# A change to a kernel

A Trainium2 kernel in Tile. Each change is traced through the code before it is run; then its result is given, and at the end why.

## The inputs

From the reference program:

~~~python
D_MODEL = 1024
BATCH = 1
SEQ = 256
DEPTH = 2
EPS = 1e-6
D_FF = -(-8 * D_MODEL // (3 * 256)) * 256
POOL_WINDOWS = (2, 4, 8, 16)
POOL_WIDTH = D_MODEL // 2
POOL_GROUP = POOL_WIDTH // len(POOL_WINDOWS)
HGRN_HEADS = 4
HGRN_DK = 128
HGRN_DV = (D_MODEL // 2) // HGRN_HEADS
HGRN_CHUNK = 64
HGRN_KW = HGRN_HEADS * HGRN_DK
HGRN_VW = HGRN_HEADS * HGRN_DV
HYB_IN = POOL_WIDTH + 2 * HGRN_KW + 2 * HGRN_VW
HYB_OUT = POOL_WIDTH + HGRN_VW
DIL_GROUPS = ((128, 1), (512, 4), (2048, 16))
ATT_HEADS_PER_GROUP = 8
ATT_HEAD_DIM = 64
ATT_GROUP_WIDTH = ATT_HEADS_PER_GROUP * ATT_HEAD_DIM
N_ATT_HEADS = len(DIL_GROUPS) * ATT_HEADS_PER_GROUP
ATT_QKV = 3 * len(DIL_GROUPS) * ATT_GROUP_WIDTH
ATT_OUT = ATT_GROUP_WIDTH
REL_BUCKETS = 32
REL_MAX_DIST = 2048
N_HYB = (DEPTH + 1) // 2
N_ATT = DEPTH // 2
D_MIX = D_MODEL
FOX_HEADS = 8
FOX_HEAD_DIM = 64
FOX_WIDTH = FOX_HEADS * FOX_HEAD_DIM
Q_BLOCK = 128
S5_WIDTH = D_MIX - FOX_WIDTH
S5_GROUP = 16
S5_STATE = 64
def setup_inputs(seed=0):
    out = dict(first_inputs(seed))
    for name, value in second_inputs(seed + 1).items():
        if name != "x":
            out[name + "_2"] = value
    return out
def setup_inputs(seed=0):
    import zlib
    import numpy as np
    out = dict(_drawn_inputs(seed))
    spreads = {}
    factors = {'s5_a_re_2': 64.0,
     's5_a_im_2': 33.464,
     's5_log_dt_2': 41.136,
     's5_b_re_2': 40.496,
     's5_b_im_2': 38.424,
     's5_c_re_2': 51.176,
     's5_c_im_2': 43.112,
     's5_b_glu_2': 52.529,
     'mlstm_conv_b_2': 27.375,
     'mlstm_i_bias_2': 36.987,
     'moe_b_group_2': 22.079,
     'moe_b_expert_2': 26.955}
    for name, (base, spread) in spreads.items():
        noise = np.random.default_rng([zlib.crc32(name.encode()), seed]).standard_normal(out[name].shape)
        drawn = base * np.exp(spread * noise) if base else spread * noise
        out[name] = jnp.asarray(drawn.astype(out[name].dtype))
    for name, factor in factors.items():
        out[name] = (out[name] * factor).astype(out[name].dtype)
    return out
~~~

## The kernel

This version passes the check below. Parts that the changes do not touch are left out, as marked.

~~~python
import math
from contextlib import ExitStack
import numpy as np
import concourse.bass as bass
import concourse.tile as tile
from concourse import mybir
F32 = mybir.dt.float32
F32R = mybir.dt.float32r
BF = mybir.dt.bfloat16
U32 = mybir.dt.uint32
I32 = mybir.dt.int32
AF = mybir.ActivationFunctionType
# ... lines 13 to 16 left out
D = 1024
# ... lines 18 to 23 left out
UNIT = 1024
# ... lines 25 to 73 left out
    P = np.zeros((128, 4, 3, 128), np.float32)
# ... lines 75 to 96 left out
    I = {k: _f32(v) for k, v in inputs.items()}
# ... lines 98 to 124 left out
    qk = w[:, 0:2].transpose(0, 3, 2, 1, 4).reshape(1024, 4 * 3 * 2 * 128)
# ... lines 126 to 164 left out
    qk = od[:, :2048].reshape(1024, 2, 8, 128).transpose(0, 2, 1, 3).reshape(1024, 2048)
# ... lines 166 to 193 left out
class K:
    def __init__(self, tc, a, out, ctx):
        self.tc, self.nc, self.a, self.out = tc, tc.nc, a, out
        nc = self.nc
        E = ctx.enter_context
        self.con = E(tc.tile_pool(name="con", bufs=1))
        self.rawp = E(tc.tile_pool(name="raw", bufs=6))
        self.spl = E(tc.tile_pool(name="spl", bufs=5))
        self.res = E(tc.tile_pool(name="res", bufs=1))
        self.sm = E(tc.tile_pool(name="sm", bufs=2))
        self.tmp = E(tc.tile_pool(name="tmp", bufs=2))
# ... lines 205 to 213 left out
        cm = self.con.tile([128, 640], F32, name="cm")
# ... lines 215 to 221 left out
        self.f40 = self.con.tile([40, 128], F32, name="f40")
# ... lines 223 to 234 left out
        st = ExitStack()
# ... lines 236 to 238 left out
    def nm(self, s):
        self.n += 1
        return f"{s}_{self.n}"
    def raw(self, name, i):
        t = self.rawp.tile([128, UNIT], F32, tag="raw", name=self.nm("raw"))
# ... lines 244 to 269 left out
        hi = pool.tile([128, UNIT], F32R, tag="whi", name=self.nm("whi"))
        lo = pool.tile([128, UNIT], F32R, tag="wlo", name=self.nm("wlo"))
# ... lines 272 to 295 left out
        if st in (1, 3):
# ... lines 297 to 317 left out
    def proj_b(self, act, name, u0, nk, ps, first=False):
# ... lines 319 to 352 left out
    def proj_a2(self, act, name, u, ps=None):
# ... lines 354 to 360 left out
        w = self.rawp.tile([128, 256], F32, tag="raw", name=self.nm("swr"))
        nc.sync.dma_start(out=w.rearrange("p (k n) -> p k n", k=8), in_=self.a[wname])
        wh = self.spl.tile([128, 256], F32R, tag="whi", name=self.nm("swh"))
        wl = self.spl.tile([128, 256], F32R, tag="wlo", name=self.nm("swl"))
# ... lines 365 to 370 left out
        ps = self.psw(nm_)
# ... lines 372 to 382 left out
    def rows40(self, src):
        V = self.nc.vector
        s = self.sm.tile([40, 128], F32R, tag="s8", name=self.nm("s8"))
        V.tensor_copy(s, src)
        V.tensor_tensor(self.f40[32:40, :], src[32:40, :], s[32:40, :].bitcast(F32), op=ALU.subtract)
        V.tensor_copy(s[32:40, :], self.f40[32:40, :])
        return s
# ... lines 390 to 399 left out
            u = self.tmp.tile([128, D], F32, tag="big", name=self.nm("xa"), bufs=2)
# ... lines 401 to 408 left out
        for _ in self.modulation(i, (0,), True):
# ... lines 410 to 412 left out
        for _ in range(self.AHEAD + 1):
# ... lines 414 to 422 left out
    def evac_feat(self, act, t, q, ps):
# ... lines 424 to 427 left out
        ts = slice(t * 128, (t + 1) * 128)
# ... lines 429 to 431 left out
    def feat(self, act, t, src, r, s8):
        nc = self.nc
        if r is not None:
            dg = self.tmp.tile([128, 128], F32, tag="diag", name=self.nm("diag"))
            nc.vector.tensor_scalar(dg, self.ident, r, None, op0=ALU.mult)
        for q in range(2):
            ps = self.psw("tf")
            if r is not None:
                nc.tensor.matmul(ps, s8, self.shift_of(q), start=True, stop=False)
            for kk in range(4):
                k = q * 4 + kk
                o = ps[:, kk * 128:(kk + 1) * 128]
                if r is None:
                    nc.tensor.transpose(o, src[:, k * 128:(k + 1) * 128], self.ident)
                else:
                    nc.tensor.matmul(o, src[:, k * 128:(k + 1) * 128], dg, start=False, stop=(kk == 3))
            self.evac_feat(act, t, q, ps)
    SEED = float(0x5F3759DF - 2 ** 31)
    RS = 1024.0 / 27.0
    def rsqrt(self, v):
        V = self.nc.vector
        n = v.shape[-1]
        t = self.sm.tile([128, n], F32, tag=f"rs_s{n}", name=self.nm("rss"), bufs=4)
        y = self.sm.tile([128, n], F32, tag=f"rs_r{n}", name=self.nm("rsr"), bufs=4)
# ... lines 456 to 462 left out
        square()
# ... lines 464 to 470 stand in the diff
        v = self.sm.tile([128, n], F32, tag=f"rs_v{n}", name=self.nm("rsv"), bufs=4)
        self.nc.vector.tensor_scalar(v, ss, self.RS ** 2 * mul, self.RS ** 2 * eps, op0=ALU.mult, op1=ALU.add)
        return self.rsqrt(v)
    SQ = RS / D ** 0.5
    def rms_of(self, halves):
        nc = self.nc
        ss = self.sm.tile([128, 2], F32, tag="ss2", name=self.nm("ss2"), bufs=4)
        sq = self.tmp.tile([128, D], BF, tag="sq", name=self.nm("sq"), bufs=1)
        for n in range(2):
            nc.scalar.activation(sq[:, n * 512:(n + 1) * 512], halves[n], AF.Square, scale=self.SQ,
                                 accum_out=ss[:, n:n + 1])
# ... lines 482 to 484 left out
    def halves(self, x):
        return [x[:, 0:512], x[:, 512:1024]]
    def join(self, ps, i, nxt):
        nc = self.nc
        act = self.act_tiles()
        gp = self.mods[i][2]
        for t in range(2):
            x = self.x[t]
            u = self.tmp.tile([128, D], F32, tag="big", name=self.nm("pay"), bufs=2)
# ... lines 494 to 500 left out
            if nxt:
                s8, ab, _ = self.mods[i + 1]
# ... lines 503 to 518 left out
    def modulation(self, i, blocks=(1, 0, 2), both=False):
        nc = self.nc
        V = nc.vector
        m = self.mods.setdefault(i, [None, None, None])
        for b in blocks:
# ... lines 524 to 528 left out
            bias = self.sm.tile([64, 512], F32, tag="adab", name=self.nm("adab"))
# ... lines 530 to 532 left out
            acc = (self.res.tile([128, D], F32, tag="yh", name=self.nm("modp")) if both and b == 0 else
                   self.tmp.tile([128, D], F32, tag="modp", name=self.nm("modp"), bufs=1))
# ... lines 535 to 580 left out
    def ffn(self, act, l, hook=None):
        nc = self.nc
        ps = [[self.pso("fo") for n in range(2)] for t in range(2)]
        with self.tc.tile_pool(name=f"ff{l}", bufs=2) as P, self.tc.tile_pool(name=f"fx{l}", bufs=3) as X:
# ... lines 585 to 627 left out
    def down(self, ps, act, name, u, first, last, late=None):
# ... lines 629 to 631 left out
        def part(t):
            ts = slice(t * 128, t * 128 + 128)
            for n in range(2):
                c = slice(n * 512, n * 512 + 512)
                nc.tensor.matmul(ps[t][n], hh[:, ts], wh[:, c], start=first, stop=False)
                nc.tensor.matmul(ps[t][n], hh[:, ts], wl[:, c], start=False, stop=False)
            for n in range(2):
                c = slice(n * 512, n * 512 + 512)
                nc.tensor.matmul(ps[t][n], hl[:, ts], wh[:, c], start=False, stop=last)
# ... lines 641 to 651 left out
    def out_proj(self, ps, yact, name, ks, nk, hold=HOLD):
        yh, yl = yact
# ... lines 654 to 659 left out
        yh = self.res.tile([128, 8, 256], F32R, tag="yh", name=self.nm("yh"))
        yl = self.res.tile([128, 8, 256], F32R, tag="yl", name=self.nm("yl"))
# ... lines 662 to 687 left out
    def hybrid(self, act):
        nc, tc, a = self.nc, self.tc, self.a
        with tc.tile_pool(name="hy", bufs=1) as P:
# ... lines 691 to 700 left out
                Mr = self.rawp.tile([128, i1 - i0, 128], F32, tag="raw", name=self.nm("raw"))
# ... lines 702 to 840 left out
                sq = self.tmp.tile([128, D], BF, tag="sq", name=self.nm("sq"), bufs=1)
# ... lines 842 to 868 left out
        ps = self.psw("arb")
# ... lines 870 to 874 left out
    def dilated(self, act):
        nc, tc, a = self.nc, self.tc, self.a
        with tc.tile_pool(name="at", bufs=1) as P:
# ... lines 878 to 898 left out
            for pr in range(4):
# ... lines 900 to 910 left out
                for hh in range(2):
                    slot = pr * 2 + hh
                    PT = P.tile([128, 2, 3, 256], F32, tag="apt", name=self.nm("apt"), bufs=2)
                    for t in range(2):
                        W = 128 * (t + 1)
                        ts = slice(t * 128, (t + 1) * 128)
# ... lines 917 to 955 left out
                nc.scalar.copy(yh[:, pr, :], po[:, 0:256])
                nc.vector.tensor_tensor(yl[:, pr, :], po[:, 0:256], yh[:, pr, :].bitcast(F32), op=ALU.subtract)
# ... lines 958 to 960 left out
    def ln_setup(self, i):
        nc = self.nc
        gr = self.res.tile([128, D], F32, tag="gp", name=self.nm("lngr"))
# ... lines 964 to 976 stand in the diff
        w = self.sm.tile([128, 8, 32], F32, tag="gwt", name=self.nm("gwt"), bufs=1)
        nc.sync.dma_start(out=w, in_=self.a["moe_gw"][l])
        g = self.sm.tile([128, 2, 20], F32, tag="gsb", name=self.nm("gsb"), bufs=1)
        nc.sync.dma_start(out=g[:, 1], in_=self.a["moe_gb"][l:l + 1, :].to_broadcast([128, 20]))
        if norm:
            c = self.sm.tile([128, 2, 8], F32, tag="gbc", name=self.nm("gbc"), bufs=1)
            nc.sync.dma_start(out=c, in_=self.a["ln_c"][2 * l])
            pb = self.psw("gb")
            for k in range(8):
                nc.tensor.matmul(pb[:, 20:40], c[:, 1, k:k + 1].to_broadcast([128, 128]), w[:, k, 0:20],
                                 start=(k == 0), stop=(k == 7))
            V.tensor_tensor(w, w, c[:, 0, :, None].to_broadcast([128, 8, 32]), op=ALU.mult)
            for k in range(8):
                nc.tensor.matmul(pb[:, 0:20], self.ones, w[:, k, 0:20], start=(k == 0), stop=(k == 7))
# ... lines 991 to 997 stand in the diff
            self.gx = self.res.tile([128, 8, 256], F32, tag="hTh", name=self.nm("zT"))
            self.gp = self.psw("gw")
        ts = slice(t * 128, t * 128 + 128)
        for q in range(2):
# ... lines 1002 to 1009 stand in the diff
        return o
    def logits(self):
# ... lines 1012 to 1021 stand in the diff
            s2 = self.sm.tile([128, 2], F32, tag="ss2", name=self.nm("ss2"), bufs=4)
            for n in range(2):
                c = slice(n * 512, (n + 1) * 512)
                V.scalar_tensor_tensor(z[:, c], x[:, c], DN_ALPHA, ps[t][n], op0=ALU.mult, op1=ALU.add,
                                       accum_out=s2[:, n:n + 1])
            mu = self.sm.tile([128, 1], F32, tag="mu", name=self.nm("mu"), bufs=4)
# ... lines 1028 to 1044 stand in the diff
            nc.scalar.activation(x[:, c], x[:, c], AF.Copy, scale=r)
# ... lines 1046 to 1058 stand in the diff
        for t in range(2):
# ... lines 1060 to 1076 stand in the diff
            V.tensor_scalar(mu, s2[:, 0:1], s2[:, 1:2], -1.0 / D, op0=ALU.add, op1=ALU.mult)
# ... lines 1078 to 1097 stand in the diff
        g = nc.gpsimd
        pr = P.tile([128, 3, 16], F32, name="s5p")
        nc.sync.dma_start(out=pr, in_=a["s5_p"])
        are, aim = pr[:, 0], pr[:, 1]
# ... lines 1102 to 1135 left out
        v.tensor_tensor(den, are, are, op=ALU.mult)
# ... lines 1137 to 1149 left out
        for q in range(4):
            js = slice(q * 4, q * 4 + 4)
            E = P.tile([128, 4, 2, 256], F32, tag="s5E", name=self.nm("s5E"), bufs=2)
# ... lines 1153 to 1180 left out
        c0 = self.rawp.tile([128, 2, 16, 32], F32, tag="raw", name=self.nm("raw"))
# ... lines 1182 to 1194 left out
    def even(self, act):
        nc, tc, a = self.nc, self.tc, self.a
        with tc.tile_pool(name="ev", bufs=1) as P:
            yact = self.y_tiles()
            yh, yl = yact
# ... lines 1200 to 1221 left out
            def state_space(jj):
                bt = self.rawp.tile([128, 4, 2, 128], F32, tag="raw", name=self.nm("raw"))
# ... lines 1224 to 1226 left out
                    tb = self.rawp.tile([128, 2, 2, 256], F32, tag="raw", name=self.nm("raw"))
# ... lines 1228 to 1230 left out
                for q in range(4):
# ... lines 1232 to 1238 left out
                    m = self.tmp.tile([128, 2, 2, 256], F32, tag="big", name=self.nm("em"), bufs=2)
# ... lines 1240 to 1252 left out
                    outs.append((j, oc, os_))
                py = self.psw("ey")
                terms = ((0, 0, 0), (0, 1, 2), (1, 0, 2), (1, 1, 1))
                for ti, (w, i, ci) in enumerate(terms):
                    for q, (j, oc, os_) in enumerate(outs):
                        nc.tensor.matmul(py[32 * q:32 * q + 32, 0:256], s5c[:, ci, j, :], (oc, os_)[w][:, i, :],
# ... lines 1259 to 1265 stand in the diff
                qT = P.tile([128, 256], F32, tag="eq", name=self.nm("eq"), bufs=2)
                kt = kz[pr % 2]
                p = self.proj_a2(act, "ev_qk", pr * 2, self.pso("eqk"))
                nc.scalar.activation(qT, p[:, 0:256], AF.Copy, scale=0.125)
                nc.scalar.copy(kt[0:64, 0, :], p[0:64, 256:512])
                nc.scalar.copy(kt[64:128, 1, :], p[64:128, 256:512])
                PTs = []
                for hh in range(2):
# ... lines 1274 to 1279 left out
                    for t in range(2):
                        W = 128 * (t + 1)
                        ts = slice(t * 128, (t + 1) * 128)
# ... lines 1283 to 1298 left out
                        nc.scalar.copy(PT[:, 0:t + 1, ts], pt[:, t * 128:t * 128 + W].rearrange("p (s t) -> p s t", t=128))
# ... lines 1300 to 1306 left out
                nc.scalar.copy(yh[:, pr, :], po[:, 0:256])
                nc.vector.tensor_tensor(yl[:, pr, :], po[:, 0:256], yh[:, pr, :].bitcast(F32), op=ALU.subtract)
# ... lines 1309 to 1315 stand in the diff
            for jj in range(1, 4):
# ... lines 1317 to 1319 left out
            self.split_act(yh[:, 4:8, :], yl[:, 4:8, :], yg)
            wl = [self.split("s5_glu", kk) for kk in range(2)]
            pgs = [self.psw("eg") for _ in range(2)]
            for n in range(4):
                o = pgs[n // 2][:, (n % 2) * 256:(n % 2) * 256 + 256]
                for k in range(4):
                    wh, wlo = wl[k // 2]
# ... lines 1327 to 1352 left out
        nc.scalar.activation(w, w, AF.Ln, bias=1.0)
        nc.vector.scalar_tensor_tensor(lf, z, 0.0, w, op0=ALU.min, op1=ALU.subtract)
        return pt
    def mlstm(self, act):
        nc, tc, a = self.nc, self.tc, self.a
        with tc.tile_pool(name="ml", bufs=1) as P:
            yact = self.y_tiles()
            yh, yl = yact
# ... lines 1361 to 1369 left out
            nc.scalar.copy(fT, pf)
            bb = P.tile([128, 16], F32, name="mbb")
            nc.sync.dma_start(out=bb, in_=a["od_bias"][0:1, :].to_broadcast([128, 16]))
# ... lines 1373 to 1375 left out
            nc.vector.tensor_tensor(li, pt[:, 0:64].rearrange("p (t h) -> p t h", t=2)[:, :, 0:8],
                                    bb[:, None, 0:8].to_broadcast([128, 2, 8]), op=ALU.add)
            pc = self.psw("mc")
            nc.tensor.matmul(pc[:8, 0:256], lf[:, 0, :], self.triu, start=True, stop=False)
# ... lines 1380 to 1390 stand in the diff
            for i in range(2):
                for t in range(2):
                    nc.tensor.transpose(pm[:, (i * 2 + t) * 8:(i * 2 + t) * 8 + 8], cm[:, i, t * 128:(t + 1) * 128],
# ... lines 1394 to 1399 left out
            nc.sync.dma_start(out=cv, in_=a["od_conv"])
# ... lines 1401 to 1407 stand in the diff
                    for tap in (2, 1, 0):
                        d = 3 - tap
                        nc.vector.scalar_tensor_tensor(qk[:, i, d:256], z[:, 0:256 - d], cv[:, hd, i, tap:tap + 1],
                                                       qk[:, i, d:256], op0=ALU.mult, op1=ALU.add)
                nc.scalar.activation(qs[:, hd], qk, AF.Silu)
            def scores(hd):
                sel = self.ident[0:8, hd:hd + 1].to_broadcast([8, 128])
# ... lines 1415 to 1417 left out
                for t in range(2):
                    W = 128 * (t + 1)
                    ts = slice(t * 128, (t + 1) * 128)
# ... lines 1421 to 1427 left out
                    nc.vector.scalar_tensor_tensor(dm, ps[:, cs], 128.0 ** -0.5, dm, op0=ALU.mult, op1=ALU.mult,
                                                   accum_out=den)
# ... lines 1430 to 1432 left out
                    rl = self.sm.tile([128, 1], F32, tag="arl", name=self.nm("mrl"))
# ... lines 1434 to 1437 left out
                    nc.scalar.copy(qs[:, hd, 0:t + 1, ts], pt[:, cs].rearrange("p (s t) -> p s t", t=128))
            self.moe_ahead(1)
            for hd in range(8):
                if hd == 4:
                    values(1, False)
# ... lines 1443 to 1449 stand in the diff
                    hd = 2 * u + hh
                    vs = slice(hd * 128, hd * 128 + 128)
# ... lines 1452 to 1458 stand in the diff
            self.out_proj(acc, yact, "od_out", range(8), 8, self.HOLD2)
            return acc
    def gating(self, lg, down, P):
# ... lines 1462 to 1464 left out
        def T(n, dt=F32):
            k[0] += 1
            return P.tile([128, 2, n], dt, name=f"gs{k[0]}")
# ... lines 1468 to 1496 left out
        def weights():
            d = T(4)
            v.tensor_tensor(d, g, mg.to_broadcast([128, 2, 4]), op=ALU.subtract)
            nc.scalar.activation(d, d, AF.Exp)
            gval = T(1)
            v.tensor_reduce(gval, d, axis=AX.X, op=ALU.add)
            v.reciprocal(gval, gval)
            d = T(16)
            v.tensor_tensor(d, e16, m1.to_broadcast(B16), op=ALU.subtract)
            nc.scalar.activation(d, d, AF.Exp)
            s = T(1)
            v.tensor_reduce(s, d, axis=AX.X, op=ALU.add)
            v.reciprocal(s, s)
            v.tensor_tensor(d, d, s.to_broadcast(B16), op=ALU.mult)
            v.tensor_tensor(d, d, mask, op=ALU.mult)
            v.tensor_reduce(s, d, axis=AX.X, op=ALU.add)
            v.reciprocal(s, s)
            v.tensor_tensor(s, s, gval, op=ALU.mult)
# ... lines 1515 to 1529 stand in the diff
    def moe_ahead(self, l):
        for e, i in self.moe_order()[:self.MP[l]] if self.hi > 5 + 2 * l else ():
            t = self.pre_pool.tile([128, UNIT], F32, tag="pre", name=self.nm("mw"), bufs=self.MP[l])
            self.nc.sync.dma_start(out=t, in_=self.a["moe_w"][l * 16 + e, i])
            self.pre.append(((e, i), t))
    def moe(self, lg, l):
        nc, tc, a = self.nc, self.tc, self.a
        V = nc.vector
        acc = self.acc_tiles()
# ... lines 1539 to 1547 stand in the diff
            def tile_of(kind):
                kw = {"bufs": bufs[kind]} if kind in bufs else {}
                return pools[kind].tile([128, UNIT], F32, tag=kind, name=self.nm("mw"), **kw)
            def place(left):
                while left < len(ring) and nf[0] >= len(ring) and ring[nf[0] % len(ring)] in ("pre", "mw"):
                    nf[0] += 1
                nf[0] += 1
                return tile_of(ring[(nf[0] - 1) % len(ring)])
            def fetch(n=1):
                for _ in range(n):
                    if not order:
                        return
                    e, i = order.pop(0)
                    t = place(len(order))
                    nc.sync.dma_start(out=t, in_=a["moe_w"][l * 16 + e, i])
                    fifo.append(((e, i), t))
            def get(e, i):
                k, t = fifo.pop(0)
                assert k == (e, i), (k, e, i)
                return t
            xh, xl = self.xact
            io = P.tile([128, 64], F32, name="io")
# ... lines 1570 to 1577 left out
            mask, weights = self.gating(lg, down, P)
# ... lines 1579 to 1581 left out
            nc.tensor.matmul(pr[:, 16:32], tri[:, 0:128], mask[:, 1, :], start=False, stop=True)
            for t in range(2):
# ... lines 1584 to 1590 stand in the diff
                V.scalar_tensor_tensor(rem, pr[:, 32:48], c, rem, op0=ALU.is_gt, op1=ALU.add)
            totf = P.tile([128, 1], F32, name="totf")
            V.tensor_reduce(totf, rem, axis=AX.X, op=ALU.add)
# ... lines 1594 to 1605 stand in the diff
                xT = self.res.tile([128, 8, 256], F32, tag=tag, name=self.nm("xT"))
                for q in range(4):
                    ps = self.psw("xg")
                    for kk in range(2):
                        ks = slice((q * 2 + kk) * 128, (q * 2 + kk) * 128 + 128)
                        o = ps[:, kk * 256:kk * 256 + 256]
                        for t in range(2):
                            nc.tensor.matmul(o, xh[:, t, ks], OH[:, t, :], start=(t == 0), stop=False)
                            nc.tensor.matmul(o, xl[:, t, ks], OH[:, t, :], start=False, stop=(t == 1))
# ... lines 1615 to 1630 left out
            def hidden(G):
# ... lines 1632 to 1637 left out
                hT = P.tile([128, 128], F32, tag="hT", name=self.nm("hT"), bufs=2)
                nc.scalar.copy(hT, pt[:, 0:128])
                return hT
            def scaled(y, cw):
                yh = P.tile([128, 1024], F32R, tag="yh", name=self.nm("yh"), bufs=1)
                yl = P.tile([128, 1024], F32R, tag="yl", name=self.nm("yl"), bufs=1)
                for n in range(2):
                    c = slice(n * 512, n * 512 + 512)
                    nc.scalar.activation(yh[:, c], y[n], AF.Copy, scale=cw)
                    V.scalar_tensor_tensor(yl[:, c], y[n], cw, yh[:, c].bitcast(F32), op0=ALU.mult, op1=ALU.subtract)
# ... lines 1648 to 1655 stand in the diff
                        nc.tensor.matmul(acc[t][n], oT[:, ts], yl[:, c], start=False, stop=last, skip_group_check=True)
            def front(b):
                k = [0]
                def T(shape, dt=F32):
                    k[0] += 1
                    return P.tile(shape, dt, tag=f"v{k[0]}", name=self.nm("v"))
                has = T([128, 16])
                V.tensor_scalar(has, rem, 0.0, None, op0=ALU.is_gt)
                cs = T([128, 16])
# ... lines 1665 to 1676 left out
                    t = tile_of("raw" if b else "pre" if i < self.MP[l] else "mw")
# ... lines 1678 to 1683 left out
                for t in range(2):
                    V.scalar_tensor_tensor(sc, sel, 1.0, pos[:, t, :], op0=ALU.mult, op1=ALU.mult,
                                           accum_out=pb[:, t:t + 1])
                    V.scalar_tensor_tensor(sc, sel, 1.0, comb[:, t, :], op0=ALU.mult, op1=ALU.mult,
                                           accum_out=cb[:, t:t + 1])
                V.scalar_tensor_tensor(pb, r1.to_broadcast([128, 2]), -64.0, pb, op0=ALU.mult, op1=ALU.add)
                V.tensor_tensor(rem, rem, sel, op=ALU.subtract)
                oh = T([128, 2, 2, 64], F32R)
                oc = T([128, 2, 2, 64])
                for t in range(2):
# ... lines 1694 to 1700 stand in the diff
                    for t in range(2):
                        o = oh[:, t].rearrange("p h s -> p (h s)")
                        nc.tensor.matmul(ps, o, xh[:, t, c], start=(t == 0), stop=False)
# ... lines 1704 to 1710 stand in the diff
                        k_ = q * 4 + kk
                        nc.tensor.transpose(ps[:, kk * 128:kk * 128 + 128], xg[:, k_ * 128:(k_ + 1) * 128], self.ident)
                    evac(xb[:, q * 4:q * 4 + 4, :], ps.rearrange("p (k t) -> p k t", k=4), q)
                return w, xb, back([oc[:, t].rearrange("p h s -> p (h s)") for t in range(2)], own)
            def rest(w, xb, oT, cw):
                G = self.psw("mg")
                for i in range(4):
                    for k2 in range(2):
                        k_ = i * 2 + k2
                        for h in range(2):
                            c0 = k2 * 512 + h * 256
                            nc.tensor.matmul(G[64 * h:64 * h + 64, 0:256], xb[:, k_, 64 * h:64 * h + 64],
                                             w[i][:, c0:c0 + 256], start=(k_ == 0), stop=(k_ == 7))
                hT = hidden(G[:, 0:256].rearrange("p (h c) -> p h c", h=2))
                y = [self.psw("my") for n in range(2)]
                for n in range(2):
                    for h in range(2):
# ... lines 1728 to 1733 stand in the diff
                s0 = (p % 2) * 128
                parts = ((0, 512),) if p < 7 else ((0, 256), (256, 512))
                ws = None
                Gs = []
                for c0, c1 in parts:
                    G = self.psw("mg")[:, 0:c1 - c0]
                    if ws is None:
                        ws = []
                        for i in range(4):
                            ws.append([get(2 * p + h, i) for h in range(2)])
# ... lines 1744 to 1747 left out
                    if p == 7:
                        for i in range(4):
                            self.gate_up(G, xT, s0, ws[i], i, c0, c1)
                    Gs.append(G)
                if late is not None:
                    scatter(*late)
                oT, cw = back([OC[:, t, s0:s0 + 128] for t in range(2)])
                hT = []
                for G in Gs:
                    v = G.rearrange("p (f h c) -> p f h c", h=2, c=128)
                    hT += [hidden(v[:, f]) for f in range(v.shape[1])]
# ... lines 1759 to 1771 stand in the diff
            scatter(*late)
# ... lines 1773 to 1777 left out
            def more(b):
                with tc.If(n > b):
                    w, xb, (oT, cw) = first if b == 0 else front(b)
# ... lines 1781 to 1785 left out
    def run(self, lo=0, hi=8):
# ... lines 1787 to 1802 left out
        if 1 < lo < 5:
            with tc.tile_pool(name="s5t", bufs=2) as P:
                hook(P)
        late = ExitStack()
        for st in range(lo, hi):
            if st in (4, 6) or st > 4 and st == lo:
                late.close()
                self.pre_pool = late.enter_context(tc.tile_pool(name=f"pre{st}", bufs=1))
# ... lines 1811 to 1863 left out
~~~

## The check

Each version is built for the chip and then run in the instruction-level simulator with its race detector on. The run must end, and the outputs must be finite and agree with the reference within bounds. A version can fail by a data race, a semaphore race, a deadlock, NaN or inf, wrong values, a read of memory that it has not written, or a refusal by the build. The simulator fills memory that was never written with NaN and refuses most reads of bytes that still belong to an earlier tile. Tile gives a tile its slot at its first write; tiles of one tag take their slots in the order in which the code first writes them, while other ready work may be reordered; a deadlock over slots is found when the kernel is built.

## Change 1, to the kernel above

~~~diff
--- before.py
+++ after.py
@@ -464,7 +464,7 @@
         V.scalar_tensor_tensor(t, t, -10.0 / 3.0, t, op0=ALU.add, op1=ALU.mult)
         V.scalar_tensor_tensor(y, t, 5.0, y, op0=ALU.add, op1=ALU.mult)
         square()
-        V.scalar_tensor_tensor(y, t, -64.0 / 3.0, y, op0=ALU.add, op1=ALU.mult)
+        self.root = V.scalar_tensor_tensor(y, t, -64.0 / 3.0, y, op0=ALU.add, op1=ALU.mult)
         return y
     def rstd_of(self, ss, mul, eps):
         n = ss.shape[-1]
@@ -964,13 +964,9 @@
         br = self.res.tile([128, D], F32, tag="ab", name=self.nm("lnbr"))
         nc.sync.dma_start(out=gr, in_=self.a["ln_g"][i:i + 1, :].to_broadcast([128, D]))
         nc.sync.dma_start(out=br, in_=self.a["ln_b"][i:i + 1, :].to_broadcast([128, D]))
-        if i % 2:
-            for p in (0, 32):
-                nc.sync.dma_start(out=self.f40[p:p + 8, :], in_=self.a["ln_b"][i].rearrange("(k n) -> k n", k=8))
         if i % 2 == 0:
             self.gate_setup(i // 2, True)
-            return gr, br, None
-        return gr, br, self.rows40(self.f40)
+        return gr, br
     def gate_setup(self, l, norm):
         nc = self.nc
         V = nc.vector
@@ -991,7 +987,7 @@
             V.tensor_copy(g[:, 0], pb[:, 0:20])
             V.tensor_tensor(g[:, 1], g[:, 1], pb[:, 20:40], op=ALU.add)
         self.gate = w, g
-    def gate_logits(self, lg, t, z):
+    def gate_logits(self, lg, t, z, first=None):
         nc = self.nc
         w, g = self.gate
         if t == 0:
@@ -1002,8 +998,11 @@
             ps = self.psw("tf")
             for k in range(4):
                 nc.tensor.transpose(ps[:, k * 128:k * 128 + 128], z[:, (q * 4 + k) * 128:(q * 4 + k + 1) * 128], self.ident)
-            (nc.vector.tensor_copy if q else nc.scalar.copy)(self.gx[:, q * 4:q * 4 + 4, ts],
-                                                             ps.rearrange("p (k t) -> p k t", k=4))
+            with ExitStack() as st:
+                if first is not None:
+                    st.enter_context(self.tc.issue_after(first.ins))
+                (nc.vector.tensor_copy if q and not t else nc.scalar.copy)(self.gx[:, q * 4:q * 4 + 4, ts],
+                                                                 ps.rearrange("p (k t) -> p k t", k=4))
         o = self.gp[:, t * 32:t * 32 + 20]
         for k in range(8):
             nc.tensor.matmul(o, self.gx[:, k, ts], w[:, k, 0:20], start=(k == 0), stop=(k == 7))
@@ -1012,10 +1011,11 @@
         return self.sm.tile([128, 2, 20], F32, tag="glg", name=self.nm("glg"), bufs=1)
     def ln_gate(self, ps, cols_):
         nc = self.nc
-        gr, br, _ = cols_
+        gr, br = cols_
         V = nc.vector
         lg = self.logits()
         gs = self.gate[1]
+        st = []
         for t in range(2):
             x = self.x[t]
             z = self.tmp.tile([128, D], F32, tag="big", name=self.nm("lnz"), bufs=2)
@@ -1028,17 +1028,20 @@
             V.tensor_scalar(mu, s2[:, 0:1], s2[:, 1:2], -1.0 / D, op0=ALU.add, op1=ALU.mult)
             ss = self.sm.tile([128, 1], F32, tag="ss", name=self.nm("ss"), bufs=4)
             sq = self.tmp.tile([128, D], BF, tag="sq", name=self.nm("sq"), bufs=1)
-            nc.scalar.activation(sq, z, AF.Square, bias=mu, accum_out=ss)
-            o = self.gate_logits(lg, t, z)
+            a = nc.scalar.activation(sq, z, AF.Square, bias=mu, accum_out=ss)
+            o = self.gate_logits(lg, t, z, a if t else None)
             r = self.rstd_of(ss, 1.0 / D, LN_EPS)
-            V.scalar_tensor_tensor(lg[:, t], gs[:, 0], mu, o, op0=ALU.mult, op1=ALU.add)
-            V.scalar_tensor_tensor(lg[:, t], lg[:, t], r, gs[:, 1], op0=ALU.mult, op1=ALU.add)
+            st.append((o, mu, r))
             if t == 0:
                 for n in range(2):
                     c = slice(n * 512, (n + 1) * 512)
                     V.scalar_tensor_tensor(x[:, c], z[:, c], mu, gr[:, c], op0=ALU.add, op1=ALU.mult)
                     V.scalar_tensor_tensor(x[:, c], x[:, c], r, br[:, c], op0=ALU.mult, op1=ALU.add)
-        self.operand(0)
+        for t, (o, m, s) in enumerate(st):
+            with self.tc.issue_after(self.root.ins):
+                V.scalar_tensor_tensor(lg[:, t], gs[:, 0], m, o, op0=ALU.mult, op1=ALU.add)
+                V.scalar_tensor_tensor(lg[:, t], lg[:, t], s, gs[:, 1], op0=ALU.mult, op1=ALU.add)
+        self.operand(0, a)
         for n in range(2):
             c = slice(n * 512, (n + 1) * 512)
             V.scalar_tensor_tensor(x[:, c], z[:, c], mu, gr[:, c], op0=ALU.add, op1=ALU.mult)
@@ -1046,13 +1049,18 @@
             nc.gpsimd.tensor_tensor(x[:, c], x[:, c], br[:, c], op=ALU.add)
         self.operand(1)
         return lg
-    def operand(self, t):
+    def operand(self, t, after=None):
         nc = self.nc
         if t == 0:
             self.xact = [y.rearrange("p k t -> p (k t)").rearrange("p (t d) -> p t d", t=2) for y in self.y_tiles()]
         xh, xl = self.xact
-        nc.scalar.copy(xh[:, t, :], self.x[t])
-        nc.gpsimd.tensor_tensor(xl[:, t, :], self.x[t], xh[:, t, :].bitcast(F32), op=ALU.subtract)
+        for n in range(2):
+            c = slice(n * 512, (n + 1) * 512)
+            with ExitStack() as st:
+                if after is not None:
+                    st.enter_context(self.tc.issue_after(after.ins))
+                nc.scalar.copy(xh[:, t, c], self.x[t][:, c])
+            nc.gpsimd.tensor_tensor(xl[:, t, c], self.x[t][:, c], xh[:, t, c].bitcast(F32), op=ALU.subtract)
     def raw_logits(self, l):
         self.gate_setup(l, False)
         lg = self.logits()
@@ -1060,17 +1068,20 @@
             self.nc.vector.tensor_tensor(lg[:, t], self.gate_logits(lg, t, self.x[t]), self.gate[1][:, 1], op=ALU.add)
             self.operand(t)
         return lg
+    OFA = ((), ((1, 1),))
+    OFB = ((), ())
     def ln(self, ps, cols_, last=False):
         nc = self.nc
-        gr, br, b8 = cols_
+        gr, br = cols_
         V = nc.vector
         act = None if last else self.act_tiles()
+        halves = [slice(0, 512), slice(512, 1024)]
+        st = []
         for t in range(2):
             x = self.x[t]
             z = self.tmp.tile([128, D], F32, tag="big", name=self.nm("lnz"), bufs=2)
             s2 = self.sm.tile([128, 2], F32, tag="ss2", name=self.nm("ss2"), bufs=4)
-            for n in range(2):
-                c = slice(n * 512, (n + 1) * 512)
+            for n, c in enumerate(halves):
                 V.scalar_tensor_tensor(z[:, c], x[:, c], DN_ALPHA, ps[t][n], op0=ALU.mult, op1=ALU.add,
                                        accum_out=s2[:, n:n + 1])
             mu = self.sm.tile([128, 1], F32, tag="mu", name=self.nm("mu"), bufs=4)
@@ -1078,20 +1089,26 @@
             ss = self.sm.tile([128, 1], F32, tag="ss", name=self.nm("ss"), bufs=4)
             sq = self.tmp.tile([128, D], BF, tag="sq", name=self.nm("sq"), bufs=1)
             nc.scalar.activation(sq, z, AF.Square, bias=mu, accum_out=ss)
-            for n in range(2):
-                c = slice(n * 512, (n + 1) * 512)
-                V.scalar_tensor_tensor(x[:, c], z[:, c], mu, gr[:, c], op0=ALU.add, op1=ALU.mult)
+            st.append((x, z, mu, ss))
+        for t, (x, z, mu, ss) in enumerate(st):
+            for n, c in enumerate(halves):
+                if (t, n) in self.OFA[last]:
+                    nc.scalar.activation(z[:, c], z[:, c], AF.Identity, bias=mu)
+                    nc.gpsimd.tensor_tensor(x[:, c], z[:, c], gr[:, c], op=ALU.mult)
+                else:
+                    V.scalar_tensor_tensor(x[:, c], z[:, c], mu, gr[:, c], op0=ALU.add, op1=ALU.mult)
+        for t, (x, z, mu, ss) in enumerate(st):
             r = self.rstd_of(ss, 1.0 / D, LN_EPS)
-            if not last:
-                self.feat(act, t, x, r, b8)
-            for n in range(2):
-                c = slice(n * 512, (n + 1) * 512)
-                if not last:
+            for n, c in enumerate(halves):
+                if (t, n) in self.OFB[last]:
                     nc.scalar.activation(x[:, c], x[:, c], AF.Copy, scale=r)
                     nc.gpsimd.tensor_tensor(x[:, c], x[:, c], br[:, c], op=ALU.add)
                 else:
                     V.scalar_tensor_tensor(x[:, c], x[:, c], r, br[:, c], op0=ALU.mult, op1=ALU.add)
+                if last:
                     nc.sync.dma_start(out=self.out[t * 128:(t + 1) * 128, c], in_=x[:, c])
+            if not last:
+                self.feat(act, t, x, None, None)
         return act
     def s5_tables(self, P):
         nc, a = self.nc, self.a
@@ -1259,7 +1276,7 @@
                                          start=(ti == 0), stop=(ti == 3))
                 nc.vector.scalar_tensor_tensor(yg[:, jj, :], uT[:, jj, :], dsk[:, jj:jj + 1], py[:, 0:256],
                                                op0=ALU.mult, op1=ALU.add)
-            kz = [P.tile([128, 2, 256], F32, name=f"ekz{i}") for i in range(2)]
+            kz = [self.sm.tile([128, 2, 256], F32, tag="adab", name=f"ekz{i}") for i in range(2)]
             for z in kz:
                 nc.gpsimd.memset(z, 0.0)
             def fox(pr):
@@ -1309,7 +1326,7 @@
             state_space(0)
             pv = [self.pso("ev"), self.pso("ev")]
             self.proj_b(act, "ev_v", 0, 4, pv)
-            v = P.tile([128, 2, 512], F32, name="ev_")
+            v = self.tmp.tile([128, 2, 512], F32, tag="modp", name="ev_", bufs=1)
             for t in range(2):
                 nc.scalar.copy(v[:, t, :], pv[t])
             self.moe_ahead(0)
@@ -1380,11 +1397,10 @@
             nc.tensor.matmul(pc[:8, 128:256], lf[:, 1, :], self.triu[:, 0:128], start=False, stop=True)
             nc.tensor.matmul(pc[:8, 256:384], li[:, 0, :], self.ident, start=True, stop=True)
             nc.tensor.matmul(pc[:8, 384:512], li[:, 1, :], self.ident, start=True, stop=True)
-            FT = P.tile([8, 256], F32, name="mFT")
+            fgc = self.tmp.tile([8, 4, 256], F32, tag="modp", name="mfgc", bufs=1)
+            FT, GT, cm = fgc[:, 0], fgc[:, 1], fgc[:, 2:4]
             nc.vector.tensor_copy(FT, pc[:8, 0:256])
-            GT = P.tile([8, 256], F32, name="mGT")
             nc.vector.tensor_tensor(GT, pc[:8, 256:512], FT, op=ALU.subtract)
-            cm = P.tile([8, 2, 256], F32, name="mcm")
             nc.vector.tensor_tensor_scan(cm[:, 0, :], GT, GT, 0.0, ALU.max, ALU.max)
             nc.vector.scalar_tensor_tensor(cm[:, 1, :], FT, -1.0, cm[:, 0, :], op0=ALU.mult, op1=ALU.subtract)
             pm = self.psw("mm")
@@ -1401,7 +1417,7 @@
             qs = P.tile([128, 8, 2, 256], F32, name="mqs")
             for hd in range(8):
                 p = self.proj_a2(act, "od_qk", hd * 2, self.pso("mqk"))
-                qk = P.tile([128, 2, 256], F32, tag="mqk", name=self.nm("mqk"), bufs=2)
+                qk = self.sm.tile([128, 2, 256], F32, tag="adab", name=self.nm("mqk"))
                 for i in range(2):
                     z = p[:, i * 256:(i + 1) * 256]
                     nc.scalar.activation(qk[:, i, :], z, AF.Identity, bias=cv[:, hd, i, 4:5], scale=cv[:, hd, i, 3:4])
@@ -1443,7 +1459,8 @@
                 scores(hd)
             for u in range(4):
                 p = self.proj_a2(act, "od_o", 2 * u, self.pso("mo"))
-                so = P.tile([128, 2, 256], F32, tag="mso", name=self.nm("mso"), bufs=2)
+                sy = self.tmp.tile([128, 2, 2, 256], F32, tag="big", name=self.nm("msy"), bufs=2)
+                so, y = sy[:, 0], sy[:, 1]
                 nc.scalar.activation(so.rearrange("p c t -> p (c t)"), p, AF.Sigmoid)
                 po = self.psw("mo")
                 for hh in range(2):
@@ -1452,7 +1469,6 @@
                     o = po[:, hh * 256:hh * 256 + 256]
                     nc.tensor.matmul(o, v[:, 0, vs], qs[:, hd, 0, :], start=True, stop=False)
                     nc.tensor.matmul(o[:, 128:256], v[:, 1, vs], qs[:, hd, 1, 128:256], start=False, stop=True)
-                y = P.tile([128, 2, 256], F32, tag="myo", name=self.nm("myo"), bufs=2)
                 nc.vector.tensor_tensor(y, po.rearrange("p (c t) -> p c t", c=2), so, op=ALU.mult)
                 self.split_act(yh[:, 2 * u:2 * u + 2, :], yl[:, 2 * u:2 * u + 2, :], y)
             acc = self.acc_tiles()
@@ -1515,15 +1531,22 @@
             v.tensor_tensor(d, d, s.to_broadcast(B16), op=ALU.mult)
             return d
         return mask, weights
-    MP = (4, 4)
+    MP = (6, 10)
     CAP = 64
-    MW = 7
+    MW = 10
     def gate_up(self, G, xT, s0, w, i, c0, c1):
         for k2 in range(2):
             k = i * 2 + k2
             for h in range(2):
                 self.nc.tensor.matmul(G[64 * h:64 * h + 64, :], xT[:, k, s0 + 64 * h:s0 + 64 * h + 64],
                                       w[h][:, k2 * 512 + c0:k2 * 512 + c1], start=(k == 0), stop=(k == 7))
+    def one_hot(self, g, pos, io, P):
+        OH = P.tile([128, 2, 256], F32R, tag="OH", name=self.nm("OH"), bufs=2)
+        for t in range(2):
+            self.placed = self.nc.vector.tensor_tensor(
+                OH[:, t, :].rearrange("p (e s) -> p e s", e=4), io[:, None, :].to_broadcast([128, 4, 64]),
+                pos[:, t, g * 4:g * 4 + 4, None].to_broadcast([128, 4, 64]), op=ALU.is_equal)
+        return OH
     @staticmethod
     def moe_order():
         return [(2 * p + h, i) for p in range(8) for i in range(6) for h in range(2)]
@@ -1539,9 +1562,9 @@
         with tc.tile_pool(name=f"moe{l}", bufs=1) as P:
             order = self.moe_order()
             ring = ["pre"] * self.MP[l] + ["ab"] + ["mw"] * (self.MW - self.MP[l]) + ["whi", "wlo", "raw"] * 4 + ["whi", "wlo"] + ["raw", "big"] * 2 + ["gp", "modp"]
-            pools = {"whi": self.spl, "wlo": self.spl, "raw": self.rawp, "mw": P, "pre": self.pre_pool, "ab": self.res, "gp": self.res,
+            pools = {"whi": self.spl, "wlo": self.spl, "raw": self.rawp, "mw": P, "pre": self.pre_pool, "yh": P, "yl": P, "ab": self.res, "gp": self.res,
                      "big": self.tmp, "modp": self.tmp}
-            bufs = {"mw": self.MW - self.MP[l], "pre": self.MP[l], "modp": 1}
+            bufs = {"mw": self.MW - self.MP[l], "pre": self.MP[l], "modp": 1, "yh": 1, "yl": 1}
             fifo = self.pre
             del order[:len(fifo)]
             nf = [len(fifo)]
@@ -1584,7 +1607,9 @@
                 nc.tensor.matmul(pr[:, 32:48], one, mask[:, t, :], start=(t == 0), stop=(t == 1))
             pos = P.tile([128, 2, 16], F32, name="pos")
             V.tensor_tensor(pos, pr[:, 0:32].rearrange("p (t e) -> p t e", t=2), mask, op=ALU.mult)
-            comb = weights()
+            OH0 = self.one_hot(0, pos, io, P)
+            with self.tc.issue_after(self.placed.ins):
+                comb = weights()
             rem = P.tile([128, 16], F32, name="rem")
             V.tensor_scalar(rem, pr[:, 32:48], 64.0, None, op0=ALU.is_gt)
             for c in (128.0, 192.0):
@@ -1594,12 +1619,10 @@
             tot = P.tile([128, 1], I32, name="tot")
             V.tensor_copy(tot, totf)
             def gather(g):
-                OH = P.tile([128, 2, 256], F32R, tag="OH", name=self.nm("OH"), bufs=2)
+                OH = self.one_hot(g, pos, io, P) if g else OH0
                 OC = P.tile([128, 2, 256], F32, tag="OC", name=self.nm("OC"), bufs=2)
                 for t in range(2):
                     o = OH[:, t, :].rearrange("p (e s) -> p e s", e=4)
-                    V.tensor_tensor(o, io[:, None, :].to_broadcast([128, 4, 64]),
-                                    pos[:, t, g * 4:g * 4 + 4, None].to_broadcast([128, 4, 64]), op=ALU.is_equal)
                     nc.gpsimd.tensor_tensor(OC[:, t, :].rearrange("p (e s) -> p e s", e=4), o.bitcast(F32),
                                             comb[:, t, g * 4:g * 4 + 4, None].to_broadcast([128, 4, 64]), op=ALU.mult)
                 tag = ("hTh", "hTl")[g % 2]
@@ -1648,8 +1671,8 @@
                 return yh, yl
             def scatter(oT, ys, first, last):
                 yh, yl = ys
-                for t in range(2):
-                    for n in range(2):
+                for n in range(2):
+                    for t in range(2):
                         c = slice(n * 512, n * 512 + 512)
                         ts = slice(t * 128, t * 128 + 128)
                         nc.tensor.matmul(acc[t][n], oT[:, ts], yh[:, c], start=first, stop=False, skip_group_check=True)
@@ -1694,7 +1717,7 @@
                     V.tensor_tensor(oh[:, t], io[:, None, :].to_broadcast([128, 2, 64]),
                                     pb[:, t:t + 1, None].to_broadcast([128, 2, 64]), op=ALU.is_equal)
                     V.tensor_scalar(oc[:, t], oh[:, t].bitcast(F32), cb[:, t:t + 1], None, op0=ALU.mult)
-                xg = T([128, 1024])
+                xg = tile_of("yh" if b else "raw")
                 for n in range(2):
                     ps = self.psw("xg")
                     c = slice(n * 512, n * 512 + 512)
@@ -1704,7 +1727,7 @@
                         nc.tensor.matmul(ps, o, xl[:, t, c], start=False, stop=(t == 1))
                     nc.scalar.copy(xg[:, c], ps)
                 own = "" if b else "0"
-                xb = P.tile([128, 8, 128], F32, tag="xb" + own, name=self.nm("xb"))
+                xb = tile_of("yl" if b else "mw" if self.MP[l] < self.MW else "pre").rearrange("p (k t) -> p k t", k=8)
                 for q in range(2):
                     ps = self.psw("xt")
                     for kk in range(4):
@@ -1728,6 +1751,10 @@
                         nc.tensor.matmul(y[n][64 * h:64 * h + 64, :], hT[:, 64 * h:64 * h + 64],
                                          w[4 + h][:, n * 512:(n + 1) * 512], start=True, stop=True)
                 scatter(oT, scaled(y, cw), False, True)
+            def part(y, hT, ws, f, n):
+                for h in range(2):
+                    nc.tensor.matmul(y[n][64 * h:64 * h + 64, :], hT[f][:, 64 * h:64 * h + 64],
+                                     ws[f][h][:, n * 512:(n + 1) * 512], start=(f == 0), stop=(f == 1))
             xT, OC = gather(0)
             late = None
             for p in range(8):
@@ -1759,13 +1786,16 @@
                 if p % 2 == 1 and p < 7:
                     xT, OC = gather(p // 2 + 1)
                 y = [self.psw("my") for n in range(2)]
+                ws = []
                 for f in range(2):
-                    w = [get(2 * p + h, 4 + f) for h in range(2)]
+                    ws.append([get(2 * p + h, 4 + f) for h in range(2)])
+                    for n in range(2) if p < 7 else ():
+                        part(y, hT, ws, f, n)
+                    fetch(2)
+                if p == 7:
                     for n in range(2):
-                        for h in range(2):
-                            nc.tensor.matmul(y[n][64 * h:64 * h + 64, :], hT[f][:, 64 * h:64 * h + 64],
-                                             w[h][:, n * 512:(n + 1) * 512], start=(f == 0), stop=(f == 1))
-                    fetch(2)
+                        for f in range(2):
+                            part(y, hT, ws, f, n)
                 late = (oT, scaled(y, cw), p == 0, p == 7)
                 if p == 6:
                     first = front(0)
~~~

### Trace

1. Hunks in order.
- `rsqrt`: keeps its last instruction as `self.root`.
- `ln_setup`: drops the `f40` loads and `rows40`; returns a pair.
- `gate_logits`: `issue_after`; for t=1 both copies out of PSUM go to ScalarE.
- `ln_gate`: `lg` writes move behind both trips; tags `mu`, `rs_r1`, tile `self.gp`.
- `operand`: split into 512-column halves.
- `ln`: three passes; tags `big` (2), `mu`, `ss` (4); `feat` takes the transpose path.
- `even`: `kz` to tag `adab`; `v` to tag `modp` (1).
- `mlstm`: `FT`, `GT`, `cm` in one `modp` tile; `qk` to `adab`; `so`, `y` in one `big` tile.
- `MP` (4,4) to (6,10), `MW` 7 to 10; new `one_hot`; `pools` gains `yh`, `yl`.
- `moe`: `OH0` written early; `scatter` loops swapped; `xg`, `xb` from `tile_of`; p=7 down matmuls reordered.

2. `ln_gate`. Does `self.root` exist before use? `rstd_of` runs in both trips, so it is t=1's root. Can the edge close a cycle? The root depends on `ss` of t=1 and not on `lg`. `o` is columns 0:20 and 32:52 of one tile, `self.gp`. Trip 0's group `start=(k == 0)` to `stop=(k == 7)` ends before trip 1's begins. The Trainium skill, "PSUM — Partial Sum Buffer", states that a starting matmul clears written-bits and leaves data, so columns 0:20 stay readable. `self.gp` was already live across both trips; `psw` slot pressure is unchanged. Two `mu` and two `rs_r1` tiles fit four slots. `operand(0, a)` puts ScalarE copies after t=1's Square, which needs only `z` and `mu` of t=1. Acyclic.

3. `ln` values. Before, `feat` transposed `x*r` through `dg` and added `b8` through `shift_of`; now `x` is finished by `(x*r)+br` and transposed with `r is None`. Both give the normalised row in feature layout. `OFA[True]` is `((1, 1),)`: ScalarE writes `z+mu` in place after the Square has read `z`, GpSimd multiplies by `gr`, all three operands in SBUF. `OFB` is empty. Two `z` tiles take both `big` slots and nothing else in `ln` asks for `big`. `sq` (1) is freed after each Square. Lines 424 to 427 and 429 to 431 of `evac_feat` are left out; it takes no `r` argument. The caller of `ln_setup` is left out; both printed consumers unpack two values.

4. `kz` on `adab`. Pool `sm` has `bufs=2`, and both `kz` tiles live through all `fox` trips. Size: 2·256·4 = 2048 bytes, equal to `bias` [64,512] fp32, so no growth. Does another `adab` tile get written in that span? The only other printed users are `modulation` and `mlstm`. `even` belongs to the `ln`/`moe` stages, which use `ln_setup`; no `modulation` call is printed inside `even`. The memsets still cover all bytes before `kt` is read. In `mlstm`, `qk` is consumed by the Silu into `qs[:, hd]` each trip, so hd=2 reuses hd=0's slot and hd=7 reuses hd=5's, as with the old two buffers.

5. `modp` (1). `v` is 2·512·4 = 4096 bytes, the slot size; `fgc` is 4·256·4 = 4096. `v` dies in `even`, `fgc` in `mlstm`. `moe_ahead` inside these stages writes only `pre`. The ring's `modp` tile is consumed within `moe`, before the next mixer. All views of `fgc` start at partition 0; `FT`, `GT`, `cm[:, 0]`, `cm[:, 1]` are each written before being read. `sy` is 4096 bytes on `big`; `so` is written by the Sigmoid, `y` by the product, disjoint halves. `so.rearrange("p c t -> p (c t)")` merges contiguous dims of `sy[:, 0]`.

6. Ring counts. l=0: 6 `pre`, 1 `ab`, 4 `mw`, 12, 2, 4, 2 = 31; l=1: 10+1+0+20 = 31 (28 before). Per tag: `whi` 5, `wlo` 5, `raw` 6, `big` 2, matching pool depths. For l=1 `bufs["mw"]` is 0; is it ever passed on? The ring holds no `mw`. In `front`, `"pre" if i < self.MP[l] else "mw"` has i up to 5 (`rest` reads `w[0]` to `w[5]`), below 6 and 10, so all six are `pre`. `xb` picks `pre` for l=1. Never passed.

7. Slots for `front(0)`, issued at the end of p=6. It holds six `pre`, one `raw` (`xg`), and `xb` (`mw` for l=0, a seventh `pre` of ten for l=1). The `w` and `xb` tiles stay until `rest`. Does a weight of p=7 need a slot they hold? `place` skips `pre` and `mw` for the last 30 fetches (`left < 31`, items 65 to 95). Items 0 to 64 take ring positions in turn, so items 62, 63, 64 are the last `pre` tiles, belonging to p=5 (items 60 to 71); they are consumed before p=6 ends. The last `mw` tiles for l=0 are items 38 to 41. For l=0, items 65 onward: positions 3 to 5 skipped, `ab` 65, positions 11 to 30 are 66 to 85, `ab` 86, positions 11 to 19 are 87 to 95. `raw` tiles: 68, 71, 74, 77, 80, 82, 89, 92, 95. `xg` is the next `raw` write after 95 at the latest; only 89, 92, 95 outlive p=6, so a slot frees. For l=1 the sequence is the same, as positions 3 to 9 are skipped. Prefetch deeper than the 21 free positions only stalls a DMA on an earlier item's matmuls. The initial `fetch` depth is left out (lines 1570 to 1577, 1744 to 1747).

8. `front(b)`, b>0, inside `tc.If`. `w` uses six `raw`; `xg` takes `yh`, `xb` takes `yl`, one slot each, 4096 bytes as in `scaled`. Order on `yh`: `xg` is read by the transposes into `xb`, then `scaled` writes `yh`. On `yl`: `xb` is read by the `G` matmuls in `rest`; `scaled` writes `yl` after `y`, which depends on `G`. The earlier `yh`, `yl` were released by the prior `scatter`. No cycle forms. `xb` is fully written by q=0,1, `xg` by n=0,1.

9. p=7 matmuls. Order n=0: f=0 h=0,1 start, f=1 h=0,1 stop; then n=1. h=0 writes partitions 0:64, h=1 64:128, different quadrants, and `y[0]`, `y[1]` are separate tiles. Four weights (92 to 95) are live together on `raw`, `whi`, `wlo`, `raw`; `fetch(2)` finds `order` empty or places those already counted. In `scatter` each `acc[t][n]` keeps its `yh` then `yl` pair. `part` receives `ws` with entry f appended before use.

10. `OH0`. `io` and `pos` are written before `one_hot(0, ...)`. `weights()` follows `self.placed` on VectorE and feeds nothing back into it. `OH0` holds one of two `OH` slots until `gather(0)`; `gather(1)` takes the other. The `rearrange` for `o` remains for GpSimd's SBUF product.

11. Space. `pre` grows by 8 KiB (l=0) and 24 KiB (l=1). Beside `even`: 8 KiB freed (`kz` 4, `v` 4), net 0. Beside `mlstm`: `FT` 1, `GT` 1, `cm` 2, `mqk` 4, `mso` 4, `myo` 4 = 16 KiB freed, net +8 KiB. In `moe`: `pre`+`mw` goes from 7 to 10 units, +12 KiB; the `xg` tag, `xb` and `xb0` free 12 KiB, net 0. The total beside `mlstm` cannot be formed, since its other tiles are left out.

12. Weighing. No printed line yields a certain fault. The open points are the extra 8 KiB during `mlstm` and the unseen fetch depth. The riskiest new access is `xg = tile_of("raw")` with the six `pre` holds of `front(0)`; the `place` line `while left < len(ring) ... in ("pre", "mw")` and the `raw` count of step 7 close it. The forecast is a pass, with a refusal for space the next most likely outcome.

Verdict before the run: it passes the check (chance of passing: 66 in 100).

### Result

The version passed the check.

## Why change 1 passed

A near version deadlocked:

~~~text
DeadlockException: Deadlock detected!
Tile xb_2093_10742 (needed by I-10632, BassTileConditionalBlock from kernel.py::1797) is waiting for a slot of tag 'wlo' of pool 'spl' (bufs=5); only 4 of that tag's slots are held (by wlo_2057_10603, wlo_2060_10609, wlo_2063_10615, xb_2032_10491), but this control-flow block can't start until as many are free as its body uses.
Tile lngr_2310_11555 (needed by I-11557, InstDMACopy from kernel.py::965) is waiting for a slot of tag 'gp' of pool 'res' (bufs=1); all of that tag's slots are held by lngr_2283_11453.
[cut]
~~~

From that version to this one (the hunks that bear on the fault; 7 others are left out):

~~~diff
--- before.py
+++ after.py
@@ -1558,7 +1563,7 @@
             order = self.moe_order()
             ring = ["pre"] * self.MP[l] + ["ab"] + ["mw"] * (self.MW - self.MP[l]) + ["whi", "wlo", "raw"] * 4 + ["whi", "wlo"] + ["raw", "big"] * 2 + ["gp", "modp"]
-            pools = {"whi": self.spl, "wlo": self.spl, "raw": self.rawp, "mw": P, "pre": self.pre_pool, "ab": self.res, "gp": self.res,
+            pools = {"whi": self.spl, "wlo": self.spl, "raw": self.rawp, "mw": P, "pre": self.pre_pool, "yh": P, "yl": P, "ab": self.res, "gp": self.res,
                      "big": self.tmp, "modp": self.tmp}
-            bufs = {"mw": self.MW - self.MP[l], "pre": self.MP[l], "modp": 1}
+            bufs = {"mw": self.MW - self.MP[l], "pre": self.MP[l], "modp": 1, "yh": 1, "yl": 1}
             fifo = self.pre
             del order[:len(fifo)]
@@ -1713,5 +1718,5 @@
                                     pb[:, t:t + 1, None].to_broadcast([128, 2, 64]), op=ALU.is_equal)
                     V.tensor_scalar(oc[:, t], oh[:, t].bitcast(F32), cb[:, t:t + 1], None, op0=ALU.mult)
-                xg = self.spl.tile([128, 1024], F32, tag="whi", name=self.nm("xg"))
+                xg = tile_of("yh" if b else "raw")
                 for n in range(2):
                     ps = self.psw("xg")
@@ -1723,5 +1728,5 @@
                     nc.scalar.copy(xg[:, c], ps)
                 own = "" if b else "0"
-                xb = self.spl.tile([128, 8, 128], F32, tag="wlo", name=self.nm("xb"))
+                xb = tile_of("yl" if b else "mw" if self.MP[l] < self.MW else "pre").rearrange("p (k t) -> p k t", k=8)
                 for q in range(2):
                     ps = self.psw("xt")
~~~

The weak place is slot supply at `with tc.If(n > b)`. The rule here, as the near version's message puts it for this block and tag `wlo`: it can't start until as many slots are free as its body uses.

The near version put every `xb` on `wlo` (`bufs=5`). `xb_2032_10491`, likely from `front(0)`, is read only by `rest` inside the block. With `wlo_2057_10603`, `wlo_2060_10609` and `wlo_2063_10615` it held 4 slots, leaving 1, and the body needed more. Those three are likely weights for a later stage, freed only after the block; their lines are left out. The `gp` wait is likely a consequence.

The lines `tile_of("yh" if b else "raw")` and `tile_of("yl" if b else "mw" if self.MP[l] < self.MW else "pre")` separate the two cases. The `xb` that crosses into the block sits on `mw` or `pre`, which no printed line of the body allocates. The body's `xb` takes `yl` and its `xg` takes `yh`, single slots that `scatter(*late)` frees beforehand. The `xg` of `front(0)` sits on `raw`, but its transposes run before the block, so it keeps no slot from the six `raw` weights of `front(b)`. A chip run: not run.

The trace in hindsight. Steps 7 and 8 decided it: they placed the tiles of `front(0)` and freed `yh`, `yl` through the prior `scatter`. Neither stated the block-entry rule, so free `raw` slots at `tc.If` went uncounted, and step 12 ranked `xg` above `xb`.

Step 7 says "the last 30 fetches"; `left < 31` covers items 65 to 95, which is 31.

Step 3 rested on the left-out `evac_feat` and callers, step 4 on no `modulation` inside `even`, step 6 on the unprinted range of `i`, step 7 on the fetch depth, step 11 on unprinted tiles. The pass settles the extra 8 KiB beside `mlstm` and the fetch depth, for the build and the simulator.

To carry over. When a tile allocated inside `tc.If`, or held from outside into it, moves to a shared pool tag, count that tag's slots still held at the block's entry against what the body allocates. A tile written before the block and read inside it keeps its slot until the block has run.
